# A change to a kernel

A Trainium2 kernel in Tile. Each change is traced through the code before it is run; then its result is given, and at the end why.

## The inputs

From the reference program:

~~~python
D_MODEL = 2048
BATCH = 1
SEQ = 512
DEPTH = 1
CHUNK = 64
PLE_DIM = 256
EPS = 1e-6
ATT_HEAD_DIM = 64
ATT_WIDTH = D_MODEL // 2
ATT_HEADS = ATT_WIDTH // ATT_HEAD_DIM
BAND_CHUNKS = 9
MAX_REL_DIST = 256
GLA_HEADS = 4
GLA_WIDTH = D_MODEL // 2
GLA_DV = GLA_WIDTH // GLA_HEADS
GLA_KEY_WIDTH = GLA_WIDTH // 2
GLA_DK = GLA_KEY_WIDTH // GLA_HEADS
GLA_GATE_RANK = 16
GLA_GATE_TAU = 16.0
MIX_WIDTH = ATT_WIDTH + GLA_WIDTH
IN_SPLITS = (ATT_WIDTH, ATT_WIDTH, ATT_WIDTH,
             GLA_KEY_WIDTH, GLA_KEY_WIDTH,
             GLA_WIDTH, GLA_WIDTH,
             GLA_GATE_RANK)
IN_PROJ_WIDTH = sum(IN_SPLITS)
D_FF = 5632
CONV_WIDTH = 3
kernel_name = "hybrid_chunked_attn_gla_convffn_ple"
_drawn_inputs = setup_inputs
def setup_inputs(seed: int = 0) -> dict:
    key = jax.random.key(seed)
    ks = jax.random.split(key, 20)
    f32 = jnp.float32
    def nrm(k, shape, scale):
        return jax.random.normal(k, shape, f32) * scale
    def gain(k, shape):
        return 1.0 + 0.05 * jax.random.normal(k, shape, f32)
    return {
        "x": nrm(ks[0], (BATCH, SEQ, D_MODEL), 1.0),
        "p": nrm(ks[1], (DEPTH, BATCH, SEQ, PLE_DIM), 1.0),
        "norm_mix_w": gain(ks[2], (DEPTH, D_MODEL)),
        "w_in": nrm(ks[3], (DEPTH, D_MODEL, IN_PROJ_WIDTH), D_MODEL ** -0.5),
        "att_rel_bias": nrm(ks[4], (DEPTH, ATT_HEADS, 2 * MAX_REL_DIST + 1), 0.3),
        "w_gla_gate_up": nrm(ks[5], (DEPTH, GLA_GATE_RANK, GLA_KEY_WIDTH), GLA_GATE_RANK ** -0.5),
        "b_gla_gate": nrm(ks[6], (DEPTH, GLA_KEY_WIDTH), 0.5),
        "gla_norm_w": gain(ks[7], (DEPTH, GLA_DV)),
        "w_out": nrm(ks[8], (DEPTH, MIX_WIDTH, D_MODEL), MIX_WIDTH ** -0.5),
        "norm_ffn_w": gain(ks[9], (DEPTH, D_MODEL)),
        "w_ffn_up": nrm(ks[10], (DEPTH, D_MODEL, 2 * D_FF), D_MODEL ** -0.5),
        "w_ffn_conv": nrm(ks[11], (DEPTH, CONV_WIDTH, 2 * D_FF), CONV_WIDTH ** -0.5),
        "b_ffn_conv": nrm(ks[12], (DEPTH, 2 * D_FF), 0.02),
        "w_ffn_down": nrm(ks[13], (DEPTH, D_FF, D_MODEL), D_FF ** -0.5),
        "norm_ple_w": gain(ks[14], (DEPTH, D_MODEL)),
        "w_ple_gate": nrm(ks[15], (DEPTH, D_MODEL, D_MODEL), D_MODEL ** -0.5),
        "w_ple_proj": nrm(ks[16], (DEPTH, PLE_DIM, D_MODEL), PLE_DIM ** -0.5),
        "final_norm_w": gain(ks[17], (D_MODEL,)),
    }
def setup_inputs(seed=0):
    import zlib
    import numpy as np
    out = dict(_drawn_inputs(seed))
    spreads = {}
    factors = {'gla_norm_w': 2.707, 'b_ffn_conv': 4.21, 'norm_ple_w': 21.289, 'att_rel_bias': 3.219}
    for name, (base, spread) in spreads.items():
        noise = np.random.default_rng([zlib.crc32(name.encode()), seed]).standard_normal(out[name].shape)
        drawn = base * np.exp(spread * noise) if base else spread * noise
        out[name] = __import__('jax').numpy.asarray(drawn.astype(out[name].dtype))
    for name, factor in factors.items():
        out[name] = (out[name] * factor).astype(out[name].dtype)
    return out
~~~

## The kernel

This version passes the check below. Parts that the changes do not touch are left out, as marked.

~~~python
from contextlib import ExitStack
import concourse.bass as bass
import concourse.tile as tile
from concourse import mybir
from concourse.masks import make_identity
from concourse._compat import with_exitstack
F32 = mybir.dt.float32
F32R = mybir.dt.float32r
I32 = mybir.dt.int32
AF = mybir.ActivationFunctionType
ALU = mybir.AluOpType
P = 128
T = 512
D = 2048
KD = D // P
CHUNK = 64
NCH = T // CHUNK
TT = T // P
EPS = 1e-6
DFF = 5632
FB = DFF // P
CHUNKS = (16, 14, 14)
TAU = 16.0
NEG = -1.0e30
OPS = ("R11", "R21", "R22", "N1", "T3", "N2", "T4")
PRODUCTS = {"P1": ("L11", "R11", "A"), "P2": ("L12", "R21", "B"), "P6": ("S2", "N2", "A"), "P5": ("S1", "N1", "C"),
            "P7": ("S3", "T3", "A"), "P3": ("S4", "R22", "C"), "P4": ("L22", "T4", "A"),
            "PP": ("L11", None, None)}
PLAIN = ("P1", "P2", "P6", "P5", "P7", "P3", "P4")
HALVES = ("P1", "P2", "P6", "P7", "P4", "P5", "P3")
RINGS = {"wr": ("r0", "r1", "r2"), "w": ("w0", "w1", "w2")}
SHIFT = {"v": 32, "pp": 48}
SPLIT = (P, 2096)
FRONT_RINGS = {"u": ("u0", "u1"), "c": ("c0",), "x": ("r6",)}
BACK_RINGS = {"u": ("u2", "u3", "u0", "u1"), "c": ("c1", "c2", "c0"), "x": ("x0", "x1")}
PAIR_TAGS = ("r3", "r4", "r5", "r6", "r7", "u0", "u1", "c0")
LATE = ("c1", "x0", "x1", "u2", "u3", "c2", "r8")
@with_exitstack
def encoder_block(ctx: ExitStack, tc: tile.TileContext, A, out):
    nc = tc.nc
    PSUM = bass.MemoryType.PSUM
    cp = ctx.enter_context(tc.tile_pool(name="const", bufs=1))
    tp = ctx.enter_context(tc.tile_pool(name="tmp", bufs=1))
    pg = ctx.enter_context(tc.tile_pool(name="pages", bufs=1))
    dp = ctx.enter_context(tc.tile_pool(name="dram", bufs=1, space=bass.MemoryType.DRAM))
    pctx = ExitStack()
    pm = pctx.enter_context(tc.tile_pool(name="pm", bufs=4, space=PSUM))
    pa = pctx.enter_context(tc.tile_pool(name="pa", bufs=4, space=PSUM))
    class InOrder:
        def __init__(self, engine):
            self.engine, self.on = engine, False
        def __getattr__(self, name):
            f = getattr(self.engine, name)
            def call(*args, **kw):
                ins = f(*args, **kw)
                if self.on:
                    tc.keep_in_program_order(ins)
                return ins
            return call
    vec, act, ten = InOrder(nc.vector), InOrder(nc.scalar), InOrder(nc.tensor)
    ident = cp.tile([P, P], F32, name="ident")
    make_identity(nc, ident)
    ones = cp.tile([P, P], F32, name="ones")
    nc.gpsimd.memset(ones, 1.0)
    columns = cp.tile([P, 4 * KD + 8], F32, name="cols")
    cols, epst, warm = columns[:, :4 * KD + 6], columns[:, 4 * KD + 6:4 * KD + 7], columns[:, 4 * KD + 7:]
# ... lines 67 to 83 left out
    def page(ring, name, dt=F32, shape=(P, 1024)):
        tags = rings[ring]
        i = counts.get(ring, 0)
        counts[ring] = i + 1
        tag = tags[i % len(tags)]
        return page_pool(tag).tile(list(shape), dt, tag=tag, name=name)
    late = []
    def page_pool(tag):
        return late[0] if tag in LATE else pg
# ... lines 93 to 97 left out
    def wtile(src, name, parts=1, between=None):
        n = src.shape[1]
        raw = page("wr", name + "_r")
        both = page("w", name + "_s", F32R, SPLIT)
        hi, lo = both[:, 48:1072], both[:, 1072:2096]
        w = n // parts
        for i in range(parts):
# ... lines 105 to 107 left out
            nc.sync.dma_start(raw[:, c], src[:, c])
# ... lines 109 to 111 left out
    def split(dst, src):
        nc.scalar.activation(dst[:, 0, :], src, AF.Copy)
        nc.vector.tensor_tensor(dst[:, 1, :], src, dst[:, 0, :].bitcast(F32), ALU.subtract)
    def split_scaled(dst, src, col):
        nc.scalar.activation(dst[:, 0, :], src, AF.Copy, scale=col)
        nc.vector.scalar_tensor_tensor(dst[:, 1, :], src, col, dst[:, 0, :].bitcast(F32), ALU.mult, ALU.subtract)
    def sq_acc(src, first, cl=slice(0, T)):
        if first:
            act.activation(acc[:, cl], src, AF.Square)
        else:
            s = tp.tile([P, T], F32, tag="sq", name="sq")[:, cl]
            act.activation(s, src, AF.Square)
            vec.tensor_tensor(acc[:, cl], acc[:, cl], s, ALU.add)
    def rstd_tok(parts, n, dst):
        nt = parts[0].shape[1] // P
        ms = psum_aux("ms")
        for t in range(nt):
            for i, sumsq in enumerate(parts):
# ... lines 130 to 171 left out
    def place(kt, half):
        t = first[kt // 4] if half and kt < 8 else front.x["R11" if kt < 8 else "R22" if half else "R21", kt % 8 // 4]
# ... lines 174 to 182 left out
    def vproj(src, c, evict, begins=False, between=None):
        ps = [psum_mm(f"v{c}_{t}") for t in range(TT)]
        for kp in range(KD // 2):
            xs = []
            if begins and kp > 0:
                xs.append(load_input(2 * kp))
            hi, lo = wtile(src[c, kp], f"wv{c}_{kp}", 2 if begins and kp < 2 else 1,
                           (lambda: xs.append(load_input(0))) if begins and kp == 0 else None)
            if begins:
                xs.append(load_input(2 * kp + 1))
                sq_acc(xs[0], kp == 0)
                sq_acc(xs[1], False)
                if kp == KD // 2 - 1:
                    first_stats()
            if between is not None:
                between(kp)
            for j in range(2):
                kt = 2 * kp + j
                wh = hi[:, j * T:(j + 1) * T]
                wl = lo[:, j * T:(j + 1) * T]
                for t in range(TT):
                    x = place(kt, t // 2)
                    sl = slice(t % 2 * P, t % 2 * P + P)
                    nc.tensor.matmul(ps[t], x[:, 0, sl], wh, start=kt == 0, stop=False)
                    nc.tensor.matmul(ps[t], x[:, 0, sl], wl, start=False, stop=False)
                    nc.tensor.matmul(ps[t], x[:, 1, sl], wh, start=False, stop=kt == KD - 1)
        for t in range(TT):
            evict(t, ps[t])
    def first_stats():
        rstd_tok([acc], D, rtok)
        nc.scalar.activation(rb, rstd_bc(rtok), AF.Copy)
    xa, xb = [], []
    def scratch(name, shape):
        return dp.tile(list(shape), F32, name=name)
# ... lines 217 to 232 stand in the diff
        vec.tensor_tensor(ops["T3"], b1, a1, ALU.subtract)
        store("T3")
        vec.scalar_tensor_tensor(ops["N2"], ops["N1"], -1.0, b1, ALU.mult, ALU.subtract)
        store("N2")
        vec.scalar_tensor_tensor(ops["T4"], ops["N2"], -1.0, b0, ALU.mult, ALU.subtract)
        store("T4")
        return ops
    X_TAGS = [(op, g) for op in ("R11", "R21", "N2", "N1", "T3", "R22", "T4") for g in range(2)]
    def xtile(op, g, name, dt=F32R):
        pool = xa[0] if X_TAGS.index((op, g)) < 6 else xb[0]
        return pool.tile([P, 2, 1024], dt, tag=f"{op}{g}", name=name)
    mixd = operand_scratch("mix", 8)
    ppd = scratch("ppd", (8, 2, P, T))
    nbank = [0]
    aux_tags = ["b4", "b5", "b6", "b7"]
    def aux_bank(name):
        nbank[0] += 1
        return pp_.tile([P, T], F32, tag=aux_tags[nbank[0] % len(aux_tags)], name=name)
    class Stage:
        def __init__(self, name, units, kb, xd, weights, after, sums, edge, last=PLAIN, begin=None, begin_at=0,
                     chained=False, pace=None, late=(), single=False, groups=None, head=None):
            head = head or edge
            self.name, self.kb, self.xd, self.weights, self.after = name, kb, xd, weights, after
            self.begin, self.begin_at, self.pace, self.late = begin, begin_at, pace, late
            self.chained, self.tail, self.quarter = chained, [None, None], None
            self.n = (4, kb - 4 - 2 * chained)
            self.x = {}
            n = len(units)
            self.units = [Unit(self, u, last if i >= n - 2 else PLAIN, head if i < 2 else edge if i >= n - 2 else sums)
                          for i, u in enumerate(units)]
            for i in range(n):
                self.units[i].pos = i
            if single:
                self.groups = [[self.units[i] for i in g] for g in groups or [(i,) for i in range(n)]]
                return
            self.units[0].first = True
            for i in range(2):
                self.units[i].head = i
                self.units[n - 2 + i].last = i
            self.groups = [self.units[:2]] + [[u] for u in self.units[2:-2]] + [self.units[-2:]]
        def load(self, op, g):
# ... lines 274 to 276 left out
            nc.sync.dma_start(t[:, 1, :w].bitcast(F32), self.xd[op, g][:, :w])
        def split(self, op, g, body=True, tails=(0, 1)):
# ... lines 279 to 284 left out
            if self.chained and g == 1:
                for i in tails:
                    c, src = slice(512 + 256 * i, 768 + 256 * i), self.tail[i][op]
                    act.activation(t[:, 0, c], src, AF.Copy)
                    vec.tensor_tensor(t[:, 1, c], src, t[:, 0, c].bitcast(F32), ALU.subtract)
# ... lines 290 to 292 left out
    class Unit:
        def __init__(self, stage, u, order, sums):
            self.stage, self.u, self.order, self.sums = stage, u, order, sums
            self.first, self.head, self.last = False, None, None
# ... lines 297 to 314 left out
    def memory_sums(unit):
        n = unit.stage.kb * P
        w = lambda q: unit.stage.weights(unit.u, q)
        for q in ("S1", "S2", "S3", "S4"):
            in_memory[unit, q] = dp.tile([P, n], F32, name=f"{unit.stage.name}{unit.u}{q}")
        S = lambda q: in_memory[unit, q]
        def first(q, src):
            tc.keep_in_program_order(nc.sync.dma_start(S(q), src, max_dma_last_dim=n))
        def added(q, src):
            tc.keep_in_program_order(nc.gpsimd.dma_start(S(q), src, accum_op=ALU.add, max_dma_last_dim=n))
        return [lambda: first("S1", w("L21")), lambda: added("S1", w("L22")), lambda: first("S3", w("L21")),
                lambda: first("S2", S("S1")), lambda: added("S2", w("L11")), lambda: added("S3", w("L11")),
                lambda: first("S4", S("S2")), lambda: added("S4", w("L12"))]
    def retire(tag):
        if tag in free:
            free.remove(tag)
        else:
            retired.append(tag)
    def release(tag):
        if tag in retired:
            retired.remove(tag)
        else:
            free.append(tag)
            issue()
    def raw_page(unit, name):
        unit.tag[name] = free.pop(0)
        t = page_pool(unit.tag[name]).tile([P, 1024], F32, tag=unit.tag[name], name=name.lower())
        unit.w[name] = t
# ... lines 343 to 346 left out
    def issue():
        kept, i = 0, 0
        while i < len(wanted):
# ... lines 350 to 359 left out
            src = lambda q: unit.stage.weights(unit.u, q)
            if name[0] == "L" or unit.sums == "mem":
                src = src if name[0] == "L" else lambda q: in_memory[unit, q]
                d = nc.sync.dma_start(t, src(name))
                if unit.stage is stages[-1] and unit.last is not None:
                    tc.keep_in_program_order(d)
            else:
                nc.sync.dma_start(t, src("L21"))
                nc.gpsimd.dma_start(t, src("L22" if name == "S1" else "L11"), accum_op=ALU.add)
# ... lines 369 to 405 left out
    def prep_high(i, own=None):
        if i >= len(steps):
            return None
        unit, prod = steps[i]
# ... lines 410 to 426 left out
        else:
            both = page("w", "wsplit", F32R, SPLIT)
            at = SHIFT.get(unit.kind, 3)
            hi, lo = both[:, at:at + 1024], both[:, at + 1024:at + 2048]
        act.activation(hi[:, :n], raw[:, :n], AF.Copy)
        unit.w[prod] = hi, lo
# ... lines 433 to 438 left out
    banks = [f"b{i}" for i in range(3)]
# ... lines 440 to 442 left out
    def product(unit, prod, between={}):
# ... lines 444 to 472 left out
    def value_collect(unit, prod):
# ... lines 474 to 478 left out
        if unit.lead.left[b] == 0:
            banks.append(tag)
        quarter, sign = QUARTERS[prod]
        s, h = int(quarter[1]) - 1, int(quarter[2]) - 1
        if h not in unit.pages:
            unit.pages[h] = page("x" if h else "u", "vo").rearrange("p (j f) -> p j f", j=2)
        for j in range(2):
            dst, src = unit.pages[h][:, j, s * 256:s * 256 + 256], t[:, j * 256:j * 256 + 256]
            r = (rtok if sign > 0 else gla["minus"])[:, 2 * h + j:2 * h + j + 1]
            if quarter not in unit.have:
                act.activation(dst, src, AF.Copy, scale=r)
            else:
                vec.scalar_tensor_tensor(dst, src, r, dst, ALU.mult, ALU.add)
# ... lines 492 to 494 left out
    def collect(unit, prod):
# ... lines 496 to 503 left out
        if unit.left[b] == 0:
            banks.append(tag)
        if unit.o is None:
            unit.o = page("u", "u").rearrange("p (s t) -> p s t", s=2)
# ... lines 508 to 521 left out
    gd = [operand_scratch(f"g{i}", n // 2) for i, n in enumerate(CHUNKS)]
    x3d = scratch("x3d", (8, P, 2, T))
    def load_x(src, unit):
        unit.xs = page("c", "xs").rearrange("p (s t) -> p s t", s=2)
        nc.sync.dma_start(unit.xs, src[unit.u])
# ... lines 527 to 529 left out
    def squares(unit, at, c=slice(0, T)):
        def square(s):
            if unit.first and s == 0:
                act.activation(acc[:, c], unit.xs[:, s, c], AF.Square)
            else:
                sqt[unit, s] = tp.tile([P, T], F32, tag="sq", name="sq")[:, c]
                act.activation(sqt[unit, s], unit.xs[:, s, c], AF.Square)
        def add(s):
            if (unit, s) in sqt:
                vec.tensor_tensor(acc[:, c], acc[:, c], sqt[unit, s], ALU.add)
        return [(at + i, k, lambda f=f, s=s: f(s)) for i, k, f, s in ((0, 2, square, 0), (1, 1, add, 0), (1, 2, square, 1),
                                                                      (2, 1, add, 1))]
    sqt = {}
    def weighted(col, unit):
        m = unit.u
        for s in range(2):
            act.activation(unit.o[:, s, :], unit.xs[:, s, :], AF.Copy, scale=col[:, m + 8 * s:m + 8 * s + 1])
    def last_quarter(nxt, col):
        def quarter(unit, name):
            m, s, h = unit.u, int(name[1]) - 1, int(name[2]) - 1
            c = slice(256 * h, 256 * h + 256)
            a0, a1, b0, b1 = (unit.o[:, i // 2, 256 * (i % 2):256 * (i % 2) + 256] for i in range(4))
            if name == "C11":
                t = page("x", "tp").rearrange("p (o t) -> p o t", o=4)
                nxt().tail[unit.last] = dict(R11=a0, R21=b0, R22=b1, N1=t[:, 0, :], T3=t[:, 1, :], N2=t[:, 2, :], T4=t[:, 3, :])
            t = nxt().tail[unit.last]
            def add():
                vec.tensor_tensor(unit.xs[:, s, c], unit.o[:, s, c], unit.xs[:, s, c], ALU.add)
            def scale():
                act.activation(unit.o[:, s, c], unit.xs[:, s, c], AF.Copy, scale=col[:, m + 8 * s:m + 8 * s + 1])
            def parts():
                if name == "C12":
                    vec.tensor_tensor(t["N1"], a0, a1, ALU.subtract)
                    vec.scalar_tensor_tensor(t["N2"], t["N1"], -1.0, b1, ALU.mult, ALU.subtract)
                    vec.tensor_tensor(t["T3"], b1, a1, ALU.subtract)
                if name == "C21":
                    vec.scalar_tensor_tensor(t["T4"], t["N2"], -1.0, b0, ALU.mult, ALU.subtract)
            agenda[now[0] + 1] += [(1, add), (2, scale)]
            agenda[now[0] + 2].append((1, parts))
        return quarter
    def after_norm(dst, xd, col):
        def after(unit):
# ... lines 572 to 578 stand in the diff
    rb2 = rb[:, None, :].broadcast_to([P, 2, T])
    held = {}
    def after_up(unit):
        f = unit.u
        def scale():
            vec.tensor_tensor(unit.o, unit.o, rb2, ALU.mult)
            unit.c = page("c", "cv").rearrange("p (s t) -> p s t", s=2)
        def tap(s, j):
            blk = s * FB + f
            u, c = unit.o[:, s, :], unit.c[:, s, :]
            if j == 2:
                act.activation(c, u, AF.Identity, scale=cw[:, blk, 2:3], bias=cw[:, blk, 3:4])
            else:
                d = 2 - j
                vec.scalar_tensor_tensor(c[:, d:], u[:, :T - d], cw[:, blk, j:j + 1], c[:, d:], ALU.mult, ALU.add)
        def gate():
            g = unit.c[:, 1, :]
            vec.tensor_tensor(g, unit.c[:, 0, :], g, ALU.mult)
        def join():
            ci, k, second = unit.slot
            if second:
                store_pair(gd[ci], k, held[0], unit.c[:, 1, :])
            else:
                held[0] = unit.c[:, 1, :]
        if unit.pos - len(unit.stage.units) in unit.stage.late:
            return [(0, 1, scale), (1, 1, lambda: [tap(0, 2), tap(1, 2)]), (2, 1, lambda: [tap(0, 1), tap(0, 0)]),
                    (3, 1, lambda: act.activation(unit.c[:, 0, :], unit.c[:, 0, :], AF.Gelu_apprx_tanh)),
                    (3, 3, lambda: [tap(1, 1), tap(1, 0)]), (4, 1, gate), (5, 1, join)]
# ... lines 607 to 609 left out
    def load_gate(unit):
        load_x(streams[3], unit)
        unit.pp = page("x", "ppl").rearrange("p (s t) -> p s t", s=2)
        nc.sync.dma_start(unit.pp, ppd[unit.u].rearrange("s p t -> p s t"))
    def after_gate(unit):
        o, xs = unit.o, unit.xs
        return [(0, 1, lambda: vec.tensor_tensor(o, o, rb2, ALU.mult)),
# ... lines 617 to 620 left out
                (4, 0, lambda: nc.sync.dma_start(x3d[unit.u], o))] + squares(unit, 2)
    blk2 = lambda w: lambda m, q: w[m + 8 * (q[1] == "2"), int(q[2]) - 1]
    stages = [Stage("wo", list(range(8)), 8, mixd, blk2(A["w_out"]), after_norm(streams[1], h2d, nffn), "s3", "dma",
                    begin=lambda u: load_x(streams[0], u), begin_at=6, chained=True)]
    order, f0, slots = [], 0, {}
    for ci, n in enumerate(CHUNKS):
        for k in range(n // 2):
            for second in range(2):
                f = f0 + k + second * n // 2
                order.append(f)
                slots[f] = (ci, k, second)
        f0 += n
    stages.append(Stage("up", order, 8, h2d, lambda f, q: A["w_up"][f + FB * (q[1] == "2"), int(q[2]) - 1], after_up,
                        "own", "own", chained=True, pace=(22, 5.8), late={-3: 2, -2: 6, -1: 12}, head="mem"))
    stages[0].quarter = last_quarter(lambda: stages[4], nffn)
    for u in stages[1].units:
        u.slot = slots[u.u]
# ... lines 638 to 644 left out
    def embedding(unit):
        hi, lo = unit.w["PP"]
        for i in range(4):
            if i % 2 == 0:
                tag = PP_PAGES[2 * unit.u + i // 2]
                o = page_pool(tag).tile([P, 1024], F32, tag=tag, name="pp_o").rearrange("p (s t) -> p s t", s=2)
# ... lines 651 to 661 left out
    def attend(unit):
        b, M = unit.u, {}
# ... lines 664 to 666 left out
        def load_e():
            if not bias:
                bias.append(pg.tile([P, 2, T], F32, tag="r7", name="bias"))
# ... lines 670 to 693 left out
        def scores(h):
            for s in range(2):
                psc = M["psc", s, h] = psum_aux("psc")
                for i, qt in enumerate(TILES[h]):
# ... lines 698 to 702 left out
        def soft(h):
            t, at = tile_("sc", 1024, bufs=2), 0
            for s in range(2):
                for i, qt in enumerate(TILES[h]):
                    n = P * (qt + 1)
                    sc = M["sc", s, qt] = t[:, at:at + n]
                    mx = M["mx", s, qt] = tile_("mx", 4, bufs=8)
                    at += n
# ... lines 711 to 720 left out
        def turn(h):
            for s in range(2):
                ptr = M["ptr", s] = psum_aux("ptr")
                for i, qt in enumerate(TILES[h]):
                    for kt in range(qt + 1):
                        ten.transpose(ptr[:, (2 * i + kt) * P:(2 * i + kt + 1) * P], M["sc", s, qt][:, kt * P:(kt + 1) * P], ident)
        def evict(h):
            n = 3 * P if h else T
            M["PT"] = tile_("PT", 2 * T).rearrange("p (s t) -> p s t", s=2)
            for s in range(2):
                act.activation(M["PT"][:, s, :n], M["ptr", s][:, :n], AF.Copy)
        def values(h):
            if h == 0:
                M["y"] = pp_.tile([P, T], F32, tag="b3", name="py")
            for i, qt in enumerate(TILES[h]):
                for kt in range(qt + 1):
                    for s in range(2):
                        o = (2 * i + kt) * P
                        ten.matmul(M["y"][s * 64:(s + 1) * 64, qt * P:(qt + 1) * P], M["V"][:, kt, s * 64:(s + 1) * 64],
                                   M["PT"][:, s, o:o + P], start=kt == 0, stop=kt == qt)
        def result():
            if b % 2 == 0:
                ypair[:] = [page("c", "yp").rearrange("p (s t) -> p s t", s=2)]
            act.activation(ypair[0][:, b % 2, :], M["y"], AF.Copy)
        items = [(1, 1, lambda: vec.tensor_tensor(o, o, rb2, ALU.mult)), (2, 0, load_e), (2, 2, high), (3, 1, low), (4, 1, mask), (5, 0, load_v), (11, 1, result)]
        if b % 2:
            items.append((12, 1, lambda: store_pair(mixd, b // 2, ypair[0][:, 0, :], ypair[0][:, 1, :])) if b < 7 else
                         (12, 6, lambda: tails.__setitem__(0, store_pair(None, 0, ypair[0][:, 0, :], ypair[0][:, 1, :]))))
        for h in range(3):
            items += [(t + h, k, lambda f=f, h=h: f(h)) for t, k, f in (
                (5, 6, scores), (6, 1, soft), (7, 1, normal), (7, 5, turn), (8, 1, evict), (8, 4, values))]
        return items
    tails = [None, None]
    def load_heads(unit):
        g = unit.u - 8
        unit.M = {"on": page("x" if g < 3 else "c", "on").rearrange("p (s t) -> p s t", s=2)}
        nc.sync.dma_start(unit.M["on"], ond[g])
    def after_gates(unit):
        g, M = unit.u - 8, unit.M
# ... lines 760 to 766 stand in the diff
                (1 if g < 2 else 0, 1.5, lambda: act.activation(unit.o, unit.o, AF.Silu))] + (
                    [(4, 1, times), (5, 1, pair)] if g < 2 else [(1, 1, times), (1, 3, pair)] if g == 2 else
                    [(0, 3, times), (0, 4, pair)])
    gla = {}
    def gt(name, tag, cols=T):
        return gla["pool"].tile([P, cols], F32, tag=tag, name=name)
    def gla_constants():
        gla["minus"] = gt("minus", "minus", TT)
        vec.tensor_scalar(gla["minus"], rtok, -1.0, None, ALU.mult)
        gla["reset"] = reset = gt("reset", "reset")
        nc.gpsimd.memset(reset, 1.0)
        nc.gpsimd.memset(reset.rearrange("p (c j) -> p c j", j=CHUNK)[:, :, 0:1], 0.0)
        gla["causal"] = causal = gla["pool"].tile([P, P], I32, name="causal")
        nc.gpsimd.memset(causal, 1)
        nc.gpsimd.affine_select(causal, causal, pattern=[[1, P]], compare_op=ALU.is_ge, fill=0, base=0, channel_multiplier=-1)
        gla["at"] = gt("attnT", "attnT")
        nc.gpsimd.memset(gla["at"], 0.0)
        gla["up"] = gt("up2", "up2")[0:32]
        nc.sync.dma_start(gla["up"], A["gate_up"])
    by_chunk = lambda x: x.rearrange("p (c j) -> p c j", j=CHUNK)
    def gla_head(unit):
        hd, M = unit.u - 16, {}
        b = bgate[:, hd:hd + 1]
        def load_v():
            M["V"] = gt("vg", "vg", 1024).rearrange("p (t v) -> p t v", t=TT)
            nc.sync.dma_start(M["V"], vgd[hd])
        def logits():
            M["pz"] = psum_aux("pz")
            ten.matmul(M["pz"], gla["up"][:, hd * P:(hd + 1) * P], gla["lr"], start=True, stop=True)
# ... lines 796 to 825 left out
        def gates_begin():
            i = base[unit]
            for t, k, f in ((0, 0, load_v), (0, 6, logits), (1, 2, softplus), (1, 3, least), (2, 2, logs), (3, 1, sums),
                            (4, 1, powers), (4, 3, falls), (6, 1, decays)):
                agenda[i + t].append((k, f))
# ... lines 831 to 858 left out
        def masked():
            vec.copy_predicated(gla["at"].rearrange("p (t j) -> p t j", j=P),
# ... lines 861 to 872 left out
        def outputs(vb):
            po = M["po", vb] = psum_aux("po")
            for t in range(TT):
                sl = slice(t * P, (t + 1) * P)
                ten.matmul(po[:, sl], M["V"][:, t, vb * P:vb * P + P], gla["at"][:, sl], start=True, stop=t == 0)
                if t > 0:
                    ten.matmul(po[:, sl], M["S"][t][:, vb * P:(vb + 1) * P], M["eb"][:, sl], start=False, stop=True)
        def evict(vb):
            if vb == 0:
                M["o"] = (page("x", "og") if hd == 3 else pg.tile([P, 1024], F32, tag="r7", name="og")).rearrange("p (v t) -> p v t", v=2)
# ... lines 883 to 905 left out
        unit.early = gates_begin
# ... lines 907 to 923 left out
        if u >= 20:
            return A["w_v_a"][(u - 20) // 2, int(s), k, u % 2]
        if u >= 16:
            return A["w_blk"][16 + u - 16 + 4 * s, k]
        j = {"1": u, "2": 8 + u}[q[1]] if u < 8 else 24 + 2 * (u - 8) + (q[1] == "2")
        return A["w_blk"][j, int(q[2]) - 1]
    linear = Stage("in", [16, 20, 21, 17, 22, 23, 18, 8, 9, 19], 8, None, front_weights, front_after, "own", "own", single=True,
                   groups=((0,), (1, 2), (3,), (4, 5), (6,), (7,), (8,), (9,)))
    front = Stage("in", [0, 1, 2, 3, 4, 5, 6, 7, 10, 11], 8, None, front_weights, front_after, "dma", "dma", single=True)
    linear.x = front.x
    for u in linear.units:
        if u.u >= 20:
            u.kind, u.half, u.c = "v", u.u % 2, (u.u - 20) // 2
            u.pages = {}
            if u.half:
                u.lead = linear.units[u.pos - 1]
                u.banks = u.lead.banks
    embed = Stage("pp", [0, 1, 2, 3], 8, None, lambda u, q: A["w_ple_proj"][u], lambda u: [], "dma", "dma", single=True)
    for u in embed.units:
        u.order, u.uses, u.made, u.kind = ("PP",), dict(L11=1), set(), "pp"
    mids = streams[1:3] + [scratch("x2d_", (8, P, 2, T)), streams[3]]
    for ci, n in enumerate(CHUNKS):
        stages.append(Stage(f"dn{ci}", list(range(8)), n // 2, gd[ci], blk2(A[f"w_dn{ci}"]),
                            after_add(mids[ci + 1]) if ci < 2 else after_norm(streams[3], h3d, nple),
                            "dve", "own", begin=lambda u, s=mids[ci]: load_x(s, u), begin_at=0 if ci else 8, late={}, head="own" if ci == 1 else "mem"))
    stages.append(Stage("pg", list(range(8)), 8, h3d, blk2(A["w_ple_gate"]), after_gate, "own", "own", last=HALVES,
                        begin=load_gate, begin_at=9, chained=True, pace=(15, 5.3), late={}, head="mem"))
    stages[4].quarter = last_quarter(lambda: stages[8], nple)
# ... lines 952 to 958 stand in the diff
    for st in stages:
        for group in st.groups:
            base[group[0]] = base[group[-1]] = len(steps)
            steps += [(u, p) for p in group[0].order for u in group]
            for u in group:
# ... lines 964 to 970 stand in the diff
        i0 = base[a.units[-1]]
        for n, p in enumerate(PLAIN):
            op = PRODUCTS[p][1]
            for g in range(2):
                start = 2 * n + 2 + g
                if g and b.chained:
                    start = max(start, 5)
                at = 2 * n + (11 if g else 8)
                if g and b.chained and op in ("R21", "T4"):
                    at = max(at, 14 if op == "R21" else 15)
                agenda[i0 + start].append((0, lambda b=b, op=op, g=g: b.load(op, g)))
                agenda[i0 + at].append((3, lambda b=b, op=op, g=g: b.split(op, g)))
    for st in (linear, front):
        for u in st.units:
            if 16 <= u.u < 20:
                items = gla_head(u)
# ... lines 987 to 993 stand in the diff
        for g in range(2):
            kept = (op, g) == ("T3", 1)
            agenda[i0 + (13 if kept else n + 1 + g)].append((0, lambda op=op, g=g: wo.load(op, g)))
# ... lines 997 to 1003 stand in the diff
        return raw
    def embedding_split(raw, t):
        ps_[:] = [t.rearrange("p h (k t) -> p k h t", k=2)]
        act.activation(t[:, 0, :], raw, AF.Copy)
        vec.tensor_tensor(t[:, 1, :], raw, t[:, 0, :].bitcast(F32), ALU.subtract)
    raws = {}
    agenda[i0 + 2].append((0, lambda: raws.update(p=embedding_load(pg.tile([P, 1024], F32, tag="r7", name="pT")))))
    agenda[i0 + 5].append((1, lambda: embedding_split(raws["p"], xtile("T3", 1, "ps"))))
    def attention_done():
        actx.close()
        late.append(ctx.enter_context(tc.tile_pool(name="late", bufs=1, side="right", reuse_waits="tile")))
        use_rings(BACK_RINGS)
        banks.append("b3")
        free.extend(("r6", "r7", "r8"))
        issue()
        nc.sync.dma_start(cw, A["conv"])
# ... lines 1020 to 1028 stand in the diff
    for st in stages:
        for group in st.groups:
            for n, u in enumerate(group):
                if st.begin:
                    wait = st.begin_at + 9 * n * (st.name == "dn0") if u.head is not None else 2 * n * (u.last is not None)
                    if st.pace and len(group) == 1:
                        wait = int(st.pace[0] + st.pace[1] * u.pos) - 5 - base[u] + base[st.units[0]]
                    if st.name == "dn0" and u.pos == 2:
                        wait = 5
                    agenda[base[u] + n + wait].append((0, lambda u=u: u.stage.begin(u)))
    EARLY = {-10: (-3, "R21", 1), -7: (-2, "N2", 0), -6: (-1, "N2", 1)}
    x3 = {}
    half = P * D * 2
    out_lo = out[:half // 2].rearrange("(m p s t) -> m p s t", m=4, p=P, s=2)
    out_turned = {0: out[half // 2:half].rearrange("(j t q f) -> j q t f", j=2, t=P, q=2),
                  256: out[half:].rearrange("(j t q f) -> j q t f", j=2, t=P, q=4)}
    lo_half, hi_half = slice(0, 256), slice(256, T)
    def reload(i):
        t = xtile(("R11", "R21")[i // 2], i % 2, "x3", F32)
        for j in range(2):
            m = 2 * i + j
            if m < 6:
                x3[m] = t[:, j, :].rearrange("p (s t) -> p s t", s=2)
                tc.keep_in_program_order(nc.sync.dma_start(x3[m], x3d[m]))
    sq_page = {}
    both = slice(0, 2)
    def spare(name):
        tag = free.pop(0)
        return page_pool(tag).tile([P, 1024], F32, tag=tag, name=name)
# ... lines 1058 to 1067 left out
        if unit not in sq_page:
# ... lines 1069 to 1071 left out
    for n in range(3):
        agenda[end + 7 + n].append((0, lambda n=n: reload(n)))
# ... lines 1074 to 1110 left out
    xa.append(ctx.enter_context(tc.tile_pool(name="xa", bufs=1, side="right")))
    xb.append(ctx.enter_context(tc.tile_pool(name="xb", bufs=1)))
    for op, g in X_TAGS:
        front.x[op, g] = xtile(op, g, f"in_{op}{g}")
    def operand_sums(k):
# ... lines 1116 to 1118 left out
        a0, a1, b0, b1 = (pair[:, i // 2, 256 * (i % 2):256 * (i % 2) + 256] for i in range(4))
# ... lines 1120 to 1123 left out
        v.scalar_tensor_tensor(b0, b1, -1.0, b0, ALU.mult, ALU.subtract)
        for op, src in (("N2", b1), ("N1", a0), ("T3", a1), ("T4", b0)):
            split(front.x[op, k // 4][:, :, k % 4 * 256:k % 4 * 256 + 256], src)
# ... lines 1127 to 1131 left out
    with tc.tile_pool(name="first", bufs=1, side="right") as fp:
# ... lines 1133 to 1142 left out
        gl = page("wr", "wgate_r")
        nc.sync.dma_start(gl[:, :256], A["w_gate"])
        glh = page("w", "glh", F32R, SPLIT)
# ... lines 1146 to 1162 left out
    free.extend(("c0", "r0", "r1", "r2"))
# ... lines 1164 to 1167 left out
    pp_ = ctx.enter_context(tc.tile_pool(name="banks", bufs=1, space=PSUM, reuse_waits="tile"))
# ... lines 1169 to 1171 left out
    def open_attention():
        gctx.close()
        att.append(actx.enter_context(tc.tile_pool(name="att", bufs=1, side="right", reuse_waits="tile")))
    agenda[base[front.units[0]] + 9].append((1.5, open_attention))
    agenda[base[linear.units[-1]]].append((0, lambda: retire("c0")))
    use_rings(FRONT_RINGS)
    counts["u"] = 1
    for e in (vec, act, ten):
        e.on = True
    for i, (unit, prod) in enumerate(steps[:-4]):
        st = unit.stage
        now[0] = i
        todo = sorted(agenda[i], key=lambda x: x[0])
# ... lines 1185 to 1196 left out
        if st.chained and st is not wo:
            norm_step(i - base[st.units[0]])
# ... lines 1199 to 1202 left out
        if i == len(steps) - 5:
            add_gated(units[-2], both, lo_half)
        collect(unit, prod)
        if i == len(steps) - 5:
            make_square(units[-2], both, lo_half)
        if st.chained and st is not wo and unit.head is not None and i == base[unit] + 11:
            norm_root()
        if st is stages[-1] and unit.last is not None:
            if prod == "P4":
                times_norm(unit, both, lo_half)
        elif prod == unit.order[-1]:
            begin = i + 1
            if st.pace:
                begin = max(begin, base[st.units[0]] + int(st.pace[0] + st.pace[1] * unit.pos))
            if unit.pos - len(st.units) in st.late:
                begin += st.late[unit.pos - len(st.units)]
            for at, k, f in st.after(unit):
                agenda[begin + at].append((k, f))
    def sum_tokens(ms, parts):
        for t in range(2):
            for n, q in enumerate(parts):
# ... lines 1224 to 1243 left out
    u6, u7 = units[-2:]
# ... lines 1245 to 1284 left out
    finish(0)
    product(u7, "P3")
    for u in (u6, u7):
        weigh_part(u, (1,), hi)
    add_gated(u6, 0, hi)
    make_square(u6, 0, hi)
    finish(1)
    collect(u7, "P3")
    turned = {}
    def turn(c, q, j, tag):
        t = turned[c, q, j] = pp_.tile([P, T], F32, tag=tag, name="turned")
        for i in range(4):
            x = x3[q % 2 * 4 + i][:, q // 2, c + j * P:c + j * P + P]
            ten.transpose(t[:, i * P:(i + 1) * P], x, ident)
    outs = []
    def leave(c, q, j, engine):
        if len(outs) % 2 == 0:
            outs.append(spare("turned").rearrange("p (j f) -> p j f", j=2))
            o = outs[-1][:, 0]
        else:
            o = outs[-1][:, 1]
            outs.append(None)
        r = by_token[c][:, j:j + 1]
        if engine is vec:
            vec.tensor_scalar(o, turned[c, q, j], r, None, ALU.mult)
        else:
            act.activation(o, turned[c, q, j], AF.Copy, scale=r)
        nc.sync.dma_start(out_turned[c][j, q if c else q // 2], o)
# ... lines 1313 to 1320 stand in the diff
    square = sq_page[u7][:, 0, hi]
    vec.tensor_tensor(square, u7.xs[:, 0, hi], u7.xs[:, 0, hi], ALU.mult)
    weigh_part(u6, (0,), hi)
    ms1, ms2 = psum_aux("ms"), psum_aux("ms")
    sum_tokens(ms1, [acc[:, hi], sq(u6, 1, hi), sq(u7, 1, hi), sq(u6, 0, hi)])
    turn(256, 0, 0, tags[4])
    sum_tokens(ms2, [square])
    turn(256, 0, 1, tags[5])
    turn(256, 2, 0, tags[0])
    finish(3)
    by_token[256] = token_root(ms1, "root1", ms2)
# ... lines 1332 to 1338 stand in the diff
    for c, q, j, engine in ((256, 0, 0, act), (256, 0, 1, vec), (256, 2, 0, vec), (0, 3, 1, vec), (256, 2, 1, act)):
        leave(c, q, j, engine)
    turn(256, 1, 1, tags[3])
    for c, q, j, engine in ((256, 3, 0, vec), (256, 3, 1, act), (256, 1, 0, vec), (256, 1, 1, act)):
        leave(c, q, j, engine)
def _blocks(w):
    import numpy as np
    k, m = w.shape
    return np.ascontiguousarray(w.reshape(k // 1024, 8, P, m // P, P).transpose(3, 0, 2, 1, 4).reshape(m // P, k // 1024, P, 1024))
def _vblocks(w):
    import numpy as np
    return np.ascontiguousarray(w.reshape(KD // 2, 2, P, 2, T).transpose(3, 0, 2, 1, 4).reshape(2, KD // 2, P, 1024))
def _layout(x, p, norm_mix_w, w_in, att_rel_bias, w_gla_gate_up, b_gla_gate, gla_norm_w,
            w_out, norm_ffn_w, w_ffn_up, w_ffn_conv, b_ffn_conv, w_ffn_down,
            norm_ple_w, w_ple_gate, w_ple_proj, final_norm_w):
    import numpy as np
    c = np.ascontiguousarray
    cols = lambda v: c(v.reshape(-1, P).T)
    wi = w_in[0]
    a = {
        "x": c(x[0].T).reshape(KD, P, T),
        "p": c(p[0, 0].T).reshape(2, P, T),
        "cols": c(np.concatenate([cols(v) for v in (norm_mix_w[0], norm_ffn_w[0], norm_ple_w[0], final_norm_w,
                                                    b_gla_gate[0], gla_norm_w[0])], axis=1)),
        "gate_up": np.concatenate([w_gla_gate_up[0], w_gla_gate_up[0]], axis=0),
        "w_blk": _blocks(np.concatenate([wi[:, 0:2048], wi[:, 3072:4096], wi[:, 5120:6144]], axis=1)),
        "w_v_a": c(wi[:, 2048:3072].reshape(2, 2, 4, P, 2, 2, 256).transpose(4, 5, 0, 1, 3, 2, 6).reshape(2, 2, 2, 2, P, 1024)),
        "w_v_g": _vblocks(wi[:, 4096:5120]),
# ... lines 1367 to 1374 left out
    for ci, n in enumerate(CHUNKS):
# ... lines 1376 to 1381 left out
def kernel(**inputs):
# ... lines 1383 to 1387 left out
    A = {}
    for n, a in arrays.items():
        A[n] = nc.dram_tensor("in_" + n, a.shape, mybir.dt.from_np(a.dtype), kind="ExternalInput").ap()
# ... lines 1391 to 1400 left out
~~~

## The check

Each version is built for the chip and then run in the instruction-level simulator with its race detector on. The run must end, and the outputs must be finite and agree with the reference within bounds. A version can fail by a data race, a semaphore race, a deadlock, NaN or inf, wrong values, a read of memory that it has not written, or a refusal by the build. The simulator fills memory that was never written with NaN and refuses most reads of bytes that still belong to an earlier tile. Tile gives a tile its slot at its first write; tiles of one tag take their slots in the order in which the code first writes them, while other ready work may be reordered; a deadlock over slots is found when the kernel is built.

## Change 1, to the kernel above

~~~diff
--- before.py
+++ after.py
@@ -217,16 +217,16 @@
     def operand_scratch(name, kb):
         n = (min(4, kb), kb - 4)
         return {(op, g): dp.tile([P, n[g] * 256], F32, name=f"{name}_{op}{g}") for op in OPS for g in range(2)}
-    def store_operand(xd, op, k, src):
+    def store_operand(xd, op, k, src, queue=None):
         c = k % 4 * 256
-        nc.sync.dma_start(xd[op, k // 4][:, c:c + 256], src)
-    def store_pair(xd, k, a, b, t=None):
+        (queue or nc.sync).dma_start(xd[op, k // 4][:, c:c + 256], src)
+    def store_pair(xd, k, a, b, t=None, queue=None):
         t = (page("x", "tp") if t is None else t).rearrange("p (o t) -> p o t", o=4)
         a0, a1, b0, b1 = a[:, 0:256], a[:, 256:512], b[:, 0:256], b[:, 256:512]
         ops = dict(R11=a0, R21=b0, R22=b1, N1=t[:, 0, :], T3=t[:, 1, :], N2=t[:, 2, :], T4=t[:, 3, :])
         def store(*names):
             for op in names if xd else ():
-                store_operand(xd, op, k, ops[op])
+                store_operand(xd, op, k, ops[op], queue if op[0] == "R" else None)
         store("R11", "R21", "R22")
         vec.tensor_tensor(ops["N1"], a0, a1, ALU.subtract)
         store("N1")
@@ -572,7 +572,7 @@
             if unit.last is not None:
                 return [(1, 0, lambda: nc.sync.dma_start(dst[unit.u], unit.xs))] + squares(unit, 6 + unit.last * 2)
             return [(0, 1, lambda: residual(dst, unit)), (1, 2, lambda: weighted(col, unit)),
-                    (2, 1, lambda: store_pair(xd, unit.u, unit.o[:, 0, :], unit.o[:, 1, :]))] + squares(unit, 3)
+                    (2, 1, lambda: store_pair(xd, unit.u, unit.o[:, 0, :], unit.o[:, 1, :]))] + squares(unit, 3 + (unit.head == 1))
         return after
     def after_add(dst):
         return lambda unit: [({0: 2, 1: 8}.get(unit.head, 0), 1, lambda: residual(dst, unit))]
@@ -760,7 +760,7 @@
         def times():
             vec.tensor_tensor(unit.o, unit.o, M["on"], ALU.mult)
         def pair():
-            ops = store_pair(mixd if g < 3 else None, 3 + g, unit.o[:, 0, :], unit.o[:, 1, :])
+            ops = store_pair(mixd if g < 3 else None, 3 + g, unit.o[:, 0, :], unit.o[:, 1, :], queue=act if g < 2 else None)
             if g == 3:
                 tails[1] = ops
         return [(0, 1, lambda: vec.tensor_tensor(unit.o, unit.o, rb2, ALU.mult)),
@@ -952,7 +952,7 @@
     stages[0].tail = tails
     stages[:0] = [linear, front, embed]
     wo = stages[3]
-    PP_PAGES = ("u2", "u3", "c2", "u1", "c1", "c2", "u1", "c1")
+    PP_PAGES = ("u2", "u3", "c2", "x1", "u1", "c1", "c2", "x1")
     units = [u for st in stages for u in st.units]
     steps = []
     base = {}
@@ -964,7 +964,9 @@
                 u.paired = len(group) > 1
             need = [[(u, name) for name in (NEEDS[u.sums] if u.kind != "pp" else ("L11",))] for u in group]
             wanted += [e for es in zip(*need) for e in es]
-    MEMORY = ((lambda: 12, 6, (4,)), (lambda: base[stages[4].units[4]], 5, (5, 7, 8)))
+    MEMORY = [[(4, 0), lambda: 1, 3], [(4, 1), lambda: base[front.units[0]] + 4, 5]]
+    for n, (h, k) in enumerate(((5, 0), (5, 1), (7, 0), (7, 1), (8, 0), (8, 1))):
+        MEMORY.append([(h, k), lambda n=n: base[stages[4].units[4]] + 40 * n, 5])
     agenda = [[] for _ in range(len(steps) + 60)]
     now = [0]
     for a, b in zip(stages[3:], stages[4:]):
@@ -987,7 +989,7 @@
                 u.follow = lambda unit, items=items: items
                 u.early()
             elif 8 <= u.u < 12:
-                agenda[base[u] + (3, 6, 3, 6)[u.u - 8]].append((0, lambda u=u: load_heads(u)))
+                agenda[base[u] + (5, 6, 3, 6)[u.u - 8]].append((0, lambda u=u: load_heads(u)))
     i0 = base[front.units[-1]]
     for n, p in enumerate(PLAIN):
         op = PRODUCTS[p][1]
@@ -997,7 +999,7 @@
             agenda[i0 + (15 if kept else n + 5)].append((3, lambda op=op, g=g: wo.split(op, g, True, ())))
         at = (7, 7, 8, 9, 15, 10, 11)[n]
         agenda[i0 + at].append((3.5, lambda op=op: wo.split(op, 1, False, (0,))))
-        at, k = ((8, 1), (9, 1), (10, 1), (12, 1), (15, 3.6), (14, 3), (15, 3.6))[n]
+        at, k = ((9, 1), (10, 1), (11, 1), (12, 1), (15, 3.6), (14, 3), (15, 3.6))[n]
         agenda[i0 + at].append((k, lambda op=op: wo.split(op, 1, False, (1,))))
     def embedding_load(raw):
         nc.sync.dma_start(raw.rearrange("p (k t) -> p k t", k=2), A["p"].rearrange("k p t -> p k t"))
@@ -1020,9 +1022,8 @@
     def more_banks():
         aux_tags[:] = ["b6", "b7"]
         banks.extend(("b4", "b5"))
-    for b0, gap, heads in MEMORY:
-        ops = [[op for u in stages[h].units[:2] for op in memory_sums(u)] for h in heads]
-        for n, op in enumerate(sum(ops, [])):
+    for (h, k), b0, gap in MEMORY:
+        for n, op in enumerate(memory_sums(stages[h].units[k])):
             agenda[b0() + n * gap].append((0, op))
     agenda[base[front.units[7]] + 7 + 12].append((5, attention_done))
     agenda[i0 + 11].append((0, more_banks))
@@ -1313,8 +1314,9 @@
     tags = [banks.pop(0) for _ in range(6)]
     for n, (q, j) in enumerate(((1, 0), (1, 1), (3, 0), (3, 1))):
         turn(0, q, j, tags[n])
+    leave(0, 1, 0, act)
     times_norm(u7, 0, hi)
-    leave(0, 1, 0, act)
+    leave(0, 1, 1, act)
     table("sqrt_and_others")
     finish(2)
     add_gated(u7, 0, hi)
@@ -1332,7 +1334,6 @@
     weigh_part(u7, (0,), hi)
     turn(256, 2, 1, aux_tags[(nbank[0] + 1) % 2])
     turn(256, 3, 0, aux_tags[nbank[0] % 2])
-    leave(0, 1, 1, act)
     leave(0, 3, 0, act)
     turn(256, 3, 1, tags[1])
     turn(256, 1, 0, tags[2])
~~~

### Trace

1. Hunks in order.
 - `store_operand`/`store_pair` take `queue`; only ops named "R…" use it. DRAM scratch `xd[op, g]`, 256-column slices.
 - `after_norm`: `squares(unit, 3 + (unit.head == 1))`; touches `acc` and tag "sq" of `tmp` (bufs=1).
 - `after_gates.pair`: `queue=act if g < 2 else None`.
 - `PP_PAGES`: entries 3 to 7 change from u1, c1, c2, u1, c1 to x1, u1, c1, c2, x1; page tags of [P, 1024] F32.
 - `MEMORY` becomes a list with one entry per (stage, unit); DRAM tiles S1 to S4.
 - `load_heads` for g=0 moves from +3 to +5.
 - wo tail-1 splits of R11, R21, N2 move from steps 8, 9, 10 to 9, 10, 11.
 - The MEMORY loop follows the new list.
 - The end: `leave(0, 1, 0, act)` before `times_norm`, `leave(0, 1, 1, act)` right after it; the later copy is removed.

2. `(queue or nc.sync).dma_start(...)` with `queue=act`. Can an `InOrder` object be false? It defines only `__getattr__` on instances, so truth testing finds no `__bool__` or `__len__` on the type and the object is true. `act.dma_start` resolves to `nc.scalar.dma_start`, a plain fp32 SBUF-to-DRAM copy. The Trainium skill's "DMA: Bandwidth & Descriptors" page lists ACT as an HWDGE issuer for plain transfers. The copy is kept in program order on ACT; its source `unit.o` was written by `times`, traced in the step before for g < 2 (items `(4, 1, times), (5, 1, pair)`). The data dependencies are Tile's. Nothing later on ACT is needed by `times`. Closed.

3. Squares. In a head pair the 14 steps run 0 to 13, so unit 0 begins at base+13 and unit 1 at base+14. Unit 0: square 0 straight into `acc` at 16, square 1 at 17, its add at 18 (k=1). Unit 1 before: square 0 at 17. Now: square 0 at 18 (k=2), add at 19 (k=1), square 1 at 19 (k=2), add at 20. Unit 2 ends at 20, begins at 21, squares from 24. With one "sq" slot, each new square now follows the add that frees the slot. The interleaving is looser than before; closed.

4. `PP_PAGES`. `embedding` takes `tag = PP_PAGES[2 * unit.u + i // 2]` at i = 0 and 2, giving unit 0: u2, u3; unit 1: c2, x1; unit 2: u1, c1; unit 3: c2, x1. Each embed unit has `order = ("PP",)`, one step. With i0 = `base[front.units[-1]]`, the last front unit fills i0 to i0+6, so embed fills i0+7, i0+8, i0+9, i0+10, and wo starts at i0+11. Is the "x1" pool open? `attention_done` is at `base[front.units[7]] + 7 + 12` = i0-14+19 = i0+5, and there `late` is opened. Shape matches. That part closes.

5. Who else holds x1 at i0+8? After `use_rings(BACK_RINGS)`, ring "x" is ("x0", "x1"). The printed takers of `page("x", …)` from there:
 - attend b=7: begin is base+7 = i0-7, item `(12, 6, …store_pair(None, 0, …))` falls on i0+5 with k=6, after `attention_done` (k=5). `t = page("x", "tp")`.
 - gates g=3: begin i0+7, `(0, 4, pair)` on i0+7, `store_pair(None, …)`, another `page("x", "tp")`.
 Two consecutive pages of a two-tag ring occupy both x0 and x1, whatever the count's parity. g=3's `on` takes ring "c", so it does not intervene. Lines 67 to 83 (with `use_rings`) are left out, but parity does not matter here.

6. How long do these two tiles live? `ops` puts N1, T3, N2, T4 into `t`; the results become `tails[0]` and `tails[1]`, and `stages[0].tail = tails`. `Stage.split` reads `self.tail[i][op]` with `act.activation(t[:, 0, c], src, AF.Copy)` and a `vec` subtract. Order of ops over PLAIN: R11, R21, N2, N1, T3, R22, T4. Tail 0 times `(7, 7, 8, 9, 15, 10, 11)`: T3 at i0+15. Tail 1 times `(9,…),(10,…),(11,…),(12,…),(15, 3.6),(14, 3),(15, 3.6)`: T3 and T4 at i0+15. So either tp tile is read last at i0+15.

7. Does the first write of `pp_o` in x1 come later in code than the first write of tp in x1? tp's N1 is written at i0+5 or i0+7; embed unit 1 runs at i0+8. Yes. Tiles of one tag are first written in code order, so `pp_o` must wait for tp's release, which needs the T3 split traced at i0+15.

8. Can the split at i0+15 run without the embedding having finished? `split` writes wo's operand tile for ("T3", 1). The embedding's own operand is `xtile("T3", 1, "ps")`, split at i0+5, in the same tag T31, and pool `xb` has bufs=1. The T3 load for g=1 is `kept` and placed at i0+13 for that reason. So wo's T3/1 tile gets its slot only after every embed matmul that reads `ps`, those of unit 3 at i0+10 included.

9. Can unit 3's matmuls run while unit 1's x1 evictions wait? Lines 651 to 661 (the matmuls and eviction) are left out. The page exists to carry the product on to `ppd`, which `load_gate` reads, so it is filled from PSUM; the Trainium skill's PSUM page says DMA and GpSimd cannot reach PSUM, so the filler is ACT or VectorE. The kernel routes those through `act` and `vec`, which are `on` in the main loop. An eviction at i0+8 in either program-order queue stands in front of that queue's part of the T3 split at i0+15: ACT writes `t[:, 0, c]` and VectorE reads both it and `src`. The cycle: x1 eviction → release of tp → T3 split → the same queue, behind the x1 eviction.
 Should the evictions not be kept in order, unit 3's own second page is x1 too, behind unit 1's. With PSUM banks finite (`aux_tags` b4 to b7 until `more_banks` at i0+11), the blocked results of unit 1 hold their banks, later results of the same bank tags cannot start, and step 8's wait on `ps` closes the cycle again.

10. Did the old list avoid this? Its entries u2, u3, c2, u1, c1 contain no x tag. c1 was held by g=3's `on`, loaded at i0+6 and last read by `times` at i0+7, before unit 2 at i0+9. The new u1 and c1 at unit 2 are equally free; only x1 is occupied.

11. MEMORY. `memory_sums(stages[h].units[k])` runs at once, so `in_memory` exists before any load; `n` is bound by default argument. (4,0) runs at steps 1, 4, … 22; (4,1) from `base[front.units[0]] + 4` to +39, well before the up stage. The last six start 40 apart, 8 ops of gap 5 each, from up's step 28, ending near 263, before dn0 at about 308. Closed.

12. `load_heads` for g=0 at +5 still precedes its `times`, which is at begin+4 = base+11. The end: `leave(0, 1, 0)` and `leave(0, 1, 1)` keep sharing one `outs` page in the same pairing, and both read banks filled by the `turn` loop just above. tags[1] is reused by `turn(256, 3, 1)` later, so the earlier read is safe. The assignment of `by_token[0]` is in left-out lines; nothing printed shows it moved.

13. Weighing: one finding, steps 5 to 9. The page x1 is given to embed unit 1 while a wo tail occupies it until a split that itself waits for the embedding. It holds on either ring parity and needs no unlucky schedule; the left-out eviction lines are the only uncertainty. The forecast is a slot deadlock found when the kernel is built.

Verdict before the run: it deadlocks (chance of passing: 7 in 100).

### Result

The version deadlocked.

~~~text
DeadlockException: Deadlock detected!
Tile xs_7678 (needed by I-7679, InstDMACopy from kernel.py::526) is waiting for a slot of tag 'c0' of pool 'pages' (bufs=1); all of that tag's slots are held by yp_6725.
Tile pp_o_7314 (needed by I-7322, InstActivation from kernel.py::55) is waiting for a slot of tag 'x1' of pool 'late' (bufs=1); all of that tag's slots are held by tp_7283.
Tile pp_7362 (needed by I-7363, InstMatmult from kernel.py::55) is waiting for a slot of tag 'b7' of pool 'banks' (bufs=1); all of that tag's slots are held by pp_7315.
Tile wo_T31_7505 (needed by I-7506, InstDMACopy from kernel.py::277) is waiting for a slot of tag 'T31' of pool 'xb' (bufs=1); all of that tag's slots are held by ps_7140.
Tile l22_7509 (needed by I-7510, InstDMACopy from kernel.py::363) is waiting for a slot of tag 'r1' of pool 'pages' (bufs=1); all of that tag's slots are held by l11_7107.
Tile l22_7541 (needed by I-7542, InstDMACopy from kernel.py::363) is waiting for a slot of tag 'r3' of pool 'pages' (bufs=1); all of that tag's slots are held by l12_7144.
Tile l11_7575 (needed by I-7576, InstDMACopy from kernel.py::363) is waiting for a slot of tag 'r6' of pool 'pages' (bufs=1); all of that tag's slots are held by l12_7178.
Tile l12_7580 (needed by I-7581, InstDMACopy from kernel.py::363) is waiting for a slot of tag 'r7' of pool 'pages' (bufs=1); all of that tag's slots are held by s1_7180.
Tile l21_7618 (needed by I-7619, InstDMACopy from kernel.py::363) is waiting for a slot of tag 'r8' of pool 'late' (bufs=1); all of that tag's slots are held by s1_7183.
Tile l22_7650 (needed by I-7651, InstDMACopy from kernel.py::363) is waiting for a slot of tag 'r2' of pool 'pages' (bufs=1); all of that tag's slots are held by s3_7293.
Tile l11_7740 (needed by I-7741, InstDMACopy from kernel.py::363) is waiting for a slot of tag 'r4' of pool 'pages' (bufs=1); all of that tag's slots are held by s3_7470.
[cut]
~~~

## Why change 1 failed

Another version passed the same check. Against the failing version:

~~~diff
--- before.py
+++ after.py
@@ -32,7 +32,7 @@
 SHIFT = {"v": 32, "pp": 48}
 SPLIT = (P, 2096)
 FRONT_RINGS = {"u": ("u0", "u1"), "c": ("c0",), "x": ("r6",)}
-BACK_RINGS = {"u": ("u2", "u3", "u0", "u1"), "c": ("c1", "c2", "c0"), "x": ("x0", "x1")}
+BACK_RINGS = {"u": ("u1", "c1", "u0", "u3"), "c": ("c2", "c0", "u2"), "x": ("x0", "x1")}
 PAIR_TAGS = ("r3", "r4", "r5", "r6", "r7", "u0", "u1", "c0")
 LATE = ("c1", "x0", "x1", "u2", "u3", "c2", "r8")
 @with_exitstack
@@ -753,7 +753,8 @@
     tails = [None, None]
     def load_heads(unit):
         g = unit.u - 8
-        unit.M = {"on": page("x" if g < 3 else "c", "on").rearrange("p (s t) -> p s t", s=2)}
+        t = page("x", "on") if g < 3 else page_pool("c1").tile([P, 1024], F32, tag="c1", name="on")
+        unit.M = {"on": t.rearrange("p (s t) -> p s t", s=2)}
         nc.sync.dma_start(unit.M["on"], ond[g])
     def after_gates(unit):
         g, M = unit.u - 8, unit.M
@@ -952,7 +953,7 @@
     stages[0].tail = tails
     stages[:0] = [linear, front, embed]
     wo = stages[3]
-    PP_PAGES = ("u2", "u3", "c2", "x1", "u1", "c1", "c2", "x1")
+    PP_PAGES = ("u2", "u3", "c2", "u1", "c1", "u2", "u3", "c2")
     units = [u for st in stages for u in st.units]
     steps = []
     base = {}
~~~

Tile gives a slot at the first write, and the first writes of one tag go in code order. Under that rule the printed waits, joined by the reads in the code, close a cycle.

- `pp_o_7314` waits for `x1`, held by `tp_7283`. The changed `PP_PAGES` names "x1" as the second page of embed unit 1, while a tail page of `store_pair`, `page("x", "tp")`, still lives there. By its id it is likely the page of g=3.
- That page holds N1, T3, N2 and T4, and the tail splits of T3 at `i0 + 15` still read it. They write the wo operand tile, but `wo_T31_7505` waits for `T31`, held by `ps_7140`, the embedding's own operand.
- `ps` is released only after all embedding matmuls. `pp_7362` waits for `b7`, held by `pp_7315`, which is likely the bank whose eviction is `pp_o_7314`.

Every tag here has one slot, so nothing can move. The remaining printed waits, `c0` for `xs_7678` among them, are likely consequences.

The changed list `("u2", "u3", "c2", "u1", "c1", "u2", "u3", "c2")` has no x tag, so no embedding eviction waits for a `tp` page. That removes the first wait of the cycle. The repair also changes the u and c rings (c1 moves to ring u, u2 to ring c) and fixes the `on` page of g=3 to c1; ring x and its takers stay as they were. The kernel before change 1 also shared `T31` and the banks; its list had no x entry, which protected it.

On a chip. The build stops while the instructions are being ordered, so no program exists and nothing reaches a chip.

The trace in hindsight. The forecast was right. Steps 5 to 9 decided it: both x slots are taken by tail pages, T3 is read last at i0+15, and its split needs the slot of `ps`. Step 9 rested on the left-out body of `embedding` and offered two ways to close the cycle. The message prints the second, `b7` held by `pp_7315`; it also shows the eviction as an InstActivation issued through the `InOrder` wrapper, which settles the guessed route. The first way, an ordered queue alone, is not separately shown. Step 5 did not choose between the two tail pages; the ids point to the later one. Step 10's placing of `on` in c1 rested on the left-out `use_rings`. What the closings of steps 2, 3, 11 and 12 say of the run is not tested by a build that stopped.

To carry over. When a fixed list of page tags is changed in a Tile kernel with one slot per tag, find the last reader of the tile already in each new tag, and check whether that reader needs a slot or bank that is freed only after the new tile's own write.
